# A change to a kernel

A Trainium2 kernel in raw Bass. Each change is traced through the code before it is run; then its result is given, and at the end why.

## The inputs

From the reference program:

~~~python
D_MODEL = 1024
BATCH = 1
SEQ = 256
DEPTH = 1
CHUNK = 64
Q_BLOCK = 128
SB_HEADS = 8
SB_HEAD_DIM = D_MODEL // SB_HEADS
SB_WIDTH = SB_HEADS * SB_HEAD_DIM
RET_HEADS = 4
RET_KEY_DIM = D_MODEL // RET_HEADS
RET_VAL_DIM = D_MODEL // RET_HEADS
RET_QK_WIDTH = RET_HEADS * RET_KEY_DIM
RET_WIDTH = RET_HEADS * RET_VAL_DIM
ROPE_BASE = 10000.0
EPS = 1e-6
SPLIT_SIZES = (SB_WIDTH, SB_WIDTH, SB_WIDTH, SB_WIDTH,
               RET_QK_WIDTH, RET_QK_WIDTH, RET_WIDTH, RET_WIDTH,
               D_MODEL, D_MODEL)
IN_COLS = sum(SPLIT_SIZES)
SPLIT_POINTS = tuple(int(v) for v in np.cumsum(SPLIT_SIZES)[:-1])
MLA_HEADS = 8
QK_NOPE = 64
QK_ROPE = 32
QK_HEAD = QK_NOPE + QK_ROPE
V_HEAD = 64
Q_LORA = 256
KV_LORA = 128
ROPE_THETA = 10000.0
RWKV_HEADS = 8
RWKV_HEAD = 64
RWKV_DIM = RWKV_HEADS * RWKV_HEAD
DECAY_LORA = 64
AAA_LORA = 64
GATE_LORA = 128
GN_EPS = 64e-5
PEER_HEADS = 8
N_KEYS = 128
N_EXPERTS = N_KEYS * N_KEYS
D_KEY = 256
HALF_KEY = D_KEY // 2
TOPK = 16
def setup_inputs(seed=0):
    out = dict(first_inputs(seed))
    for name, value in second_inputs(seed + 1).items():
        if name != "x":
            out[name + "_2"] = value
    return out
def setup_inputs(seed=0):
    import zlib
    import numpy as np
    out = dict(_drawn_inputs(seed))
    spreads = {}
    factors = {'b_merge': 8.0,
     'sb_q_gain': 8.0,
     'sb_k_gain': 8.0,
     'ret_out_gain': 3.529,
     'norm_mix_2': 5.083,
     'q_a_norm_2': 64.0,
     'w_uq_2': 17.644,
     'kv_a_norm_2': 64.0,
     'q_norm_2': 64.0,
     'k_norm_2': 64.0,
     'w_decay_up_2': 64.0,
     'w_aaa_up_2': 3.545,
     'aaa_base_2': 5.002,
     'k_k_2': 64.0,
     'k_a_2': 7.525,
     'r_k_2': 4.091,
     'ln_x_w_2': 64.0,
     'ln_x_b_2': 200.0,
     'norm_ffn_2': 39.168,
     'w_ukv_2': 5.022,
     'w_o_mla_2': 4.987,
     'decay_base_2': 8.0,
     'w_query_2': 8.0,
     'sub_keys1_2': 8.0,
     'sub_keys2_2': 8.0,
     'expert_down_2': 8.0,
     'expert_up_2': 8.0}
    for name, (base, spread) in spreads.items():
        noise = np.random.default_rng([zlib.crc32(name.encode()), seed]).standard_normal(out[name].shape)
        drawn = base * np.exp(spread * noise) if base else spread * noise
        out[name] = __import__('jax').numpy.asarray(drawn.astype(out[name].dtype))
    for name, factor in factors.items():
        out[name] = (out[name] * factor).astype(out[name].dtype)
    return out
~~~

## The kernel

This version passes the check below. Parts that the changes do not touch are left out, as marked.

~~~python
from contextlib import ExitStack
import numpy as np
import concourse.bass as bass
from concourse import mybir
from concourse.alu_op_type import AluOpType as ALU
F32 = mybir.dt.float32
I32 = mybir.dt.int32
U32 = mybir.dt.uint32
F32R = mybir.dt.float32r
ACT = mybir.ActivationFunctionType
AX = mybir.AxisListType.X
P = 128
S = 256
TT = S // P
# ... lines 15 to 22 left out
RH, RN = 8, 64
RD = RH * RN
# ... lines 25 to 30 left out
HALF = [slice(0, 64), slice(64, 128)]
T01, T1 = slice(0, 2 * P), slice(2 * P, 3 * P)
def constants():
# ... lines 34 to 51 left out
    first = {k: np.asarray(v, np.float32) for k, v in c.items()}
    w = np.arange(RN)[None, :]
    sl = s % RN
    rate = -np.exp(-0.5)
    same = s // RN == t // RN
    c = {"upto": rate * ((s <= t) & same), "below": rate * ((s < t) & same),
         "ends": rate * np.stack([r // RN == 0, r // RN == 1], 1),
# ... lines 59 to 69 left out
    return first, second
def pack(tables):
    at, where = 0, {}
# ... lines 73 to 78 left out
        self.used, self.at = [0] * 8, {}
    def use(self, key, b):
        assert key not in self.at, key
        self.at[key] = (b, self.used[b])
# ... lines 83 to 94 left out
def program(nc, ctx, I, out):
# ... lines 96 to 138 left out
    shifted, lora_in, ones_set = sem("shifted"), sem("lora_in"), sem("ones_set")
    kk_raw, kk_squared, kk_summed, kk_rooted = (
        sem("kk_raw"), sem("kk_squared"), sem("kk_summed"), sem("kk_rooted"))
    kk_ready, bonus_raw, bonus_ready = sem("kk_ready"), sem("bonus_raw"), sem("bonus_ready")
    decay_up, keys_decayed = sem("decay_up"), sem("keys_decayed")
    chains_ready = sem("chains_ready")
    gates2_ready, blocks_masked, level_masked = sem("gates2_ready"), sem("blocks_masked"), sem("level_masked")
# ... lines 146 to 164 left out
    def fill(key, b):
        b, n = psum.use(key, b)
        if n:
            pe.wait_ge(free[b], n)
        return bank[b]
    def filled(key):
        return full[psum.at[key][0]]
    def emptied(key):
        return free[psum.at[key][0]]
    def held(eng, key):
        b, n = psum.at[key]
        eng.wait_ge(full[b], n + 1)
        return bank[b]
    def clear(eng, key):
        b, n = psum.at[key]
        eng.wait_ge(free[b], n + 1)
    side_next, block_next = [0], [0]
    def side(key):
        side_next[0] += 1
        return fill(key, 4 + (side_next[0] - 1) % 4)
# ... lines 185 to 200 left out
    def table(name):
        src, where = (I["first"], I["first_at"]) if name in I["first_at"] else (I["second"], I["second_at"])
        at, n = where[name]
# ... lines 204 to 234 left out
    def tiles_of(x):
        return [x[:, t, k * P:(k + 1) * P] for t in range(TT) for k in range(x.shape[2] // P)]
# ... lines 237 to 285 left out
    strict, incl, id64, a0 = (carve(n, RN) for n in ("strict", "incl", "id64", "a0"))
    levels = carve("levels", 6 * RN)
# ... lines 288 to 327 left out
    RW = carve("RW", TT, 3 * RD + 256)
    beta, kappa = carve("beta", TT, RD), carve("kappa", TT, RD)
    arT = carve("arT", 4, 2, S)
    betaT, kappaT = carve("betaT", 4, S), carve("kappaT", 4, S)
# ... lines 332 to 335 left out
    sg, a_, kk, kx = (carve(n, TT, RD) for n in ("sg", "a", "kk", "kx"))
# ... lines 337 to 339 left out
    states = carve("states", 4, 4, RN)
    U = hT_flat[:, TT * RD:].rearrange("p (t n) -> p t n", t=TT)
    r_, k_, v_ = (RW[:, :, j * RD:(j + 1) * RD] for j in range(3))
    y = P2[:, :, MLA_IN:MLA_IN + RD]
    g_ = P2[:, :, MLA_IN + RD:MLA_IN + 2 * RD]
    NM = P2[:, :, MLA_IN + 2 * RD:MLA_IN + 3 * RD]
    rho = NM
    NMv = NM.rearrange("p t (h n) -> p t h n", h=RH)
    vh = v_.rearrange("p t (h n) -> p t h n", h=RH)
    cursor[0] = temps
    AT, BT, D1, D2, XI, YI, T1_ = (carve(n, TT, RH, RN) for n in ("AT", "BT", "D1", "D2", "XI", "YI", "T1_"))
# ... lines 351 to 353 left out
    odds = [range(q, RH, 2) for q in range(2)]
    ks, bonus, ys = stat[:, 64:80], stat[:, 80:96], stat[:, 96:112]
    ksv, ysv, bonus_h = (x.rearrange("p (t h) -> p t h", t=TT) for x in (ks, ys, bonus))
# ... lines 357 to 360 left out
    def by_head(x):
        return x.rearrange("p t (h d) -> p t h d", h=RH)
    def each(x):
        return x.unsqueeze(3).broadcast_to([P, TT, RH, RN])
    def mask(x, n=RH):
        return x.unsqueeze(1).broadcast_to([P, n, RN])
    def chunk(t, cp):
        return slice((2 * t + cp) * RN, (2 * t + cp + 1) * RN)
# ... lines 369 to 388 left out
    for j, at in enumerate((4 * 4 * D, 5 * 4 * D, 0, 4 * D)):
# ... lines 390 to 400 left out
    HALVES, PAIRS = 4, 2
    cursor[0] = gelu_at + 4 * KEPT * S
    iota, tokens = carve("iota_keys", P), carve("tokens", TT)
    keys, keysT = carve("keys", 2, P), carve("keysT", 2, P)
    qT, sc = carve("qT", 2 * PEER_H, S), carve("sc", TH, 2, N_KEYS)
    peer_tmp = carve("peer_tmp", TT, D)
    s_now, s_rest = carve("s_now", HALVES, N_KEYS), carve("s_rest", HALVES, N_KEYS)
    best, which = carve("best", HALVES, TOPK), carve("which", HALVES, TOPK, dt=U32)
    cand, cand_rest = carve("cand", PAIRS, TOPK, TOPK), carve("cand_rest", PAIRS, TOPK * TOPK)
    best_sum, which_sum = carve("best_sum", PAIRS, TOPK), carve("which_sum", PAIRS, TOPK, dt=U32)
    TP = TT * PAIRS
    top_v, top_at = carve("top_v", TP, TOPK), carve("top_at", TP, TOPK, dt=U32)
    top_key = carve("top_key", TP, 2, TOPK, dt=U32)
    gate_norm = carve("gate_norm", TP)
    rank_u, rank = carve("rank_u", 2, TP, TOPK, dt=U32), carve("rank", 2, TP, TOPK)
    key_of, sel_key = carve("key_of", 2, TP, TOPK), carve("sel_key", 2, TP, TOPK)
# ... lines 417 to 424 stand in the diff
    def pe_turn(tag, tiles, size=4):
        for k in range(len(tiles) // size):
            pe_turn_bank(tag, tiles, k, size)
    def pe_features(tag, tmp, base, t):
        pe.wait_ge(normed, base + t + 1)
        for k in range(0, KT, 4):
            b = fill((tag, t, k // 4), 4 + 2 * t + k // 4)
            for n in range(4):
                m = pe.transpose(b[:, n * P:(n + 1) * P], tmp[:, t, (k + n) * P:(k + n + 1) * P], ident)
            m.then_inc(filled((tag, t, k // 4)), 1)
    def pe_sums(key, lhs, w, t, aside=None):
        b = block_next[0]
        block_next[0] = (b + 1) % 4
        sums = fill(key, b)[:, 0:w.shape[2]]
        for k in range(w.shape[1]):
            if aside and k == 5:
# ... lines 441 to 444 left out
    def pe_three(o, lhs, lhs_high, rhs, rhs_high, start, stop):
        pe.matmul(o, lhsT=lhs_high.bitcast(F32R), rhs=rhs_high.bitcast(F32R), start=start, stop=False,
                  skip_group_check=True)
        pe.matmul(o, lhsT=lhs_high.bitcast(F32R), rhs=rhs.bitcast(F32R), start=False, stop=False,
                  skip_group_check=True)
        return pe.matmul(o, lhsT=lhs.bitcast(F32R), rhs=rhs_high.bitcast(F32R), start=False, stop=stop,
                         skip_group_check=True)
    def pe_halves(name, hi, lo, t, halves):
        i = chunk_at[name]
        key = (*name, 0, t)
        if key not in psum.at:
            b = block_next[0]
            block_next[0] = (b + 1) % 4
            fill(key, b)
        sums = bank[psum.at[key][0]]
        for half in halves:
            h = 2 * i + half
            pe.wait_ge(w_low_made, h)
            for k in range(KT // 2):
                at = (slice(None), half * KT // 2 + k, slice(t * P, (t + 1) * P))
# ... lines 465 to 478 left out
    def pe_first_half():
        pe.wait_ge(half_in[0], 16)
        for t in range(TT):
            b = block_next[0]
            block_next[0] = (b + 1) % 4
            sums = fill(("in", 0, 0, t), b)
            for k in (0, 1):
                clear(pe, ("h1", t, k))
            for k in range(KT // 2):
                m = pe.matmul(sums, lhsT=h_raw[t][:, k, :], rhs=half_view(0)[:, k, :], start=(k == 0), stop=False,
                              skip_group_check=True)
        m.then_inc(half_done, 1)
    def pe_ada_row(r, b):
        row = fill(("ada", r), b)[0:1, :]
# ... lines 493 to 498 left out
    def pe_sb_turn(i, j):
        b = fill(("sbT", i, j), 4 + j)
# ... lines 501 to 505 left out
    def pe_sb_score(i, j):
        z, q, k = fill(("sbz", i, j), 6 + j), sb_T[j][:, 0, :], sb_T[j][:, 1, :]
        clear(pe, ("sbT", i, j))
        pe.matmul(z[:, T01], lhsT=k[:, 0:P], rhs=q, start=True, stop=False, skip_group_check=True)
        pe.matmul(z[:, T1], lhsT=k[:, P:], rhs=q[:, P:], start=False, stop=False,
                  skip_group_check=True).then_inc(filled(("sbz", i, j)), 1)
    def pe_sb_keep(i, j):
        z = fill(("sbk", i, j), 6 + j)
        pe.matmul(z[:, T01], lhsT=negtri, rhs=sb_p[j][:, T01], start=False, stop=False, skip_group_check=True)
        pe.matmul(z[:, P:2 * P], lhsT=negones, rhs=sb_p[j][:, T1], start=False, stop=False, skip_group_check=True)
        pe.matmul(z[:, T1], lhsT=negtri, rhs=sb_p[j][:, T1], start=False, stop=True,
                  skip_group_check=True).then_inc(filled(("sbk", i, j)), 1)
    def pe_sb_weigh(i, j):
        o, w = fill(("sbo", i, j), 6 + j), sb_w[j]
# ... lines 520 to 524 left out
    def pe_ret_turn(i, j):
        pe.wait_ge(ret_rotated, 2 * i + j + 1)
        for qk in range(2):
            b = fill(("retT", i, j, qk), 4 + 2 * j + qk)
# ... lines 529 to 532 left out
    def pe_ret_score(i, j):
        z, q, k = fill(("retz", i, j), 4 + 2 * j), ret_T[j][:, 0], ret_T[j][:, 1]
        clear(pe, ("retT", i, j, 1))
        for h in range(2):
            pe.matmul(z[:, T01], lhsT=k[:, h, 0:P], rhs=q[:, h, :], start=(h == 0), stop=False, skip_group_check=True)
            m = pe.matmul(z[:, T1], lhsT=k[:, h, P:], rhs=q[:, h, P:], start=False, stop=(h == 1), skip_group_check=True)
        m.then_inc(filled(("retz", i, j)), 1)
    def pe_ret_weigh(i, j):
        o, w = fill(("reto", i, j), 5 + 2 * j), ret_w[j]
# ... lines 542 to 546 left out
    def pe_first_block():
# ... lines 548 to 551 left out
        for x in range(40):
# ... lines 553 to 564 left out
            if x == 39:
                for j in range(2):
                    clear(pe, ("sbo", 3, j))
                pe_turn("oaT", tiles_of(P1[:, :, G_, :]))
# ... lines 569 to 577 left out
    def pe_merge():
        b = side(("modT",))
        pe.wait_ge(mod_in, 64)
        pe.transpose(b[:, 0:48], mod_rows[0:48, :], ident[0:48, 0:48]).then_inc(filled(("modT",)), 1)
        for c in range(2):
            for t in range(TT):
# ... lines 584 to 586 left out
                if c and t:
                    pe_halves(("sb", 1), oa_hi, oa_lo, 1, (0,))
                    pe.wait_ge(ret_done, 1)
                    pe_turn("obT", tiles_of(ret_o))
# ... lines 591 to 593 left out
        for c in range(2):
            for t in range(TT):
# ... lines 596 to 598 left out
                if c and t:
                    for k, n in ((0, 1), (2, 2)):
                        pe.wait_ge(merged_half, n)
                        pe_turn_bank("mT", tiles_of(merged1), k)
                    pe_halves(("ret", 1), h_hi, h_lo, 1, (0,))
                    pe.wait_ge(merged_half, 3)
                    pe_turn_bank("mT", tiles_of(merged1), 1)
# ... lines 606 to 612 left out
        pe_turn_bank("mT", tiles_of(merged1), 3)
# ... lines 614 to 619 left out
    def pe_mla_turn(i, j):
        b = fill(("mlaT", i, j), 4 + j)
# ... lines 622 to 626 left out
    def pe_mla_score(i, j):
        z, T = fill(("mlaz", i, j), 4 + j), mla_T[j][0:QH].rearrange("p a n -> p (a n)")
# ... lines 629 to 631 left out
    def pe_mla_keys(i, j):
        b = fill(("mlak", i, j), 4 + j)
# ... lines 634 to 637 left out
    def pe_mla_weigh(i, j):
        o, w = fill(("mlao", i, j), 4 + j), mla_s[j]
# ... lines 640 to 643 left out
    def pe_mla():
# ... lines 645 to 651 left out
        pe_turn("latT", tiles_of(lat), size=3)
# ... lines 653 to 679 left out
        pe_turn("omT", tiles_of(om))
    def pe_rwkv():
        for j, n in ((3, 256), (1, CW), (0, CW), (2, CW)):
            for t in range(TT):
                clear(pe, ("rw", j, 0, t))
                b = side(("shift", j, t))
                at = slice(MLA_IN + j * CW, MLA_IN + j * CW + n)
# ... lines 687 to 692 left out
        for t in range(TT):
            b, x = side(("ldT", t)), RW[:, t, 3 * RD:]
# ... lines 695 to 698 left out
        for w in range(2):
            for t in range(TT):
                if w == 0:
                    clear(pe, ("ldT", t))
                tok = slice(t * P, (t + 1) * P)
                pe.matmul(side(("low", t, w)), lhsT=ldT[0:65, w, tok], rhs=lora[0:65, w, :], start=True,
                          stop=True).then_inc(filled(("low", t, w)), 1)
        for t in range(TT):
            clear(pe, ("low", t, 0))
            pe.matmul(side(("upto", t)), lhsT=upto, rhs=sg[:, t, :], start=True,
                      stop=True).then_inc(filled(("upto", t)), 1)
            pe.matmul(side(("below", t)), lhsT=below, rhs=sg[:, t, :], start=True,
                      stop=True).then_inc(filled(("below", t)), 1)
        b = side(("gend",))
        for p in range(4):
            for t in range(TT):
                m = pe.matmul(b[:, 4 * p + 2 * t:4 * p + 2 * t + 2], lhsT=sg[:, t, p * P:(p + 1) * P], rhs=ends,
                              start=True, stop=True)
        m.then_inc(filled(("gend",)), 1)
        for t in range(TT):
            pe.matmul(side(("gateup", t)), lhsT=gdT[:, t * P:(t + 1) * P], rhs=w_gate, start=True,
                      stop=True).then_inc(filled(("gateup", t)), 1)
        for n, (tag, x) in enumerate((("alphaT", alpha), ("rhoT", rho), ("kappaT", kappa), ("betaT", beta))):
# ... lines 722 to 728 stand in the diff
            pe_pairs("ab", betaT, t, (2 * t, 2 * t + 1))
            for q in range(2):
                b = fill(("xi", t, q), 4 + 2 * t + q)
                for h in odds[q]:
                    for cp in range(2):
                        m = pe.matmul(b[HALF[cp], h // 2 * RN:(h // 2 + 1) * RN],
                                      lhsT=arT[HALF[q], h // 2, 0, chunk(t, cp)],
                                      rhs=betaT[HALF[q], h // 2, chunk(t, cp)], start=True, stop=True)
# ... lines 737 to 743 stand in the diff
            for h in odds[q]:
                for cp in range(2):
                    o = b[HALF[cp], h // 2 * P:h // 2 * P + P].rearrange("p (a n) -> p a n", a=2)
# ... lines 747 to 779 stand in the diff
        side_next[0] = 0
        for t in range(TT):
            b = side(("bv", t))
            for h in range(RH):
                for rows in HALF:
                    m = pe.matmul(b[rows, h * RN:(h + 1) * RN], lhsT=BT[rows, t, h, :], rhs=vh[rows, t, h, :],
                                  start=True, stop=True)
            m.then_inc(filled(("bv", t)), 1)
            for cp in range(2):
                b = side(("w", t, cp))
                for h in range(RH):
                    m = pe.matmul(b[HALF[h % 2], h // 2 * RN:(h // 2 + 1) * RN],
                                  lhsT=alpha[HALF[cp], t, h * RN:(h + 1) * RN], rhs=YI[HALF[cp], t, h, :],
                                  start=True, stop=True)
                m.then_inc(filled(("w", t, cp)), 1)
            b = side(("u0", t))
            clear(pe, ("bv", t))
            for h in range(RH):
                for rows in HALF:
                    m = pe.matmul(b[rows, h * RN:(h + 1) * RN], lhsT=YI[rows, t, h, :], rhs=T1_[rows, t, h, :],
                                  start=True, stop=True)
            m.then_inc(filled(("u0", t)), 1)
        for t in range(TT):
            for cp in range(2):
                clear(pe, ("w", t, cp))
        for c in range(4):
            t, rows = c // 2, HALF[c % 2]
            for q in range(2):
                b = side(("ws", c, q))
                pe.wait_ge(state_ready, c + 1)
                for h in odds[q]:
                    m = pe.matmul(b[rows, h // 2 * RN:(h // 2 + 1) * RN], lhsT=WT[HALF[q], h // 2, chunk(t, c % 2)],
                                  rhs=states[HALF[q], c, h // 2, :], start=True, stop=True)
                m.then_inc(filled(("ws", c, q)), 1)
# ... lines 814 to 845 stand in the diff
        for part in range(2):
            for t in range(TT):
                pe_block(("o_mla",), omT, t, part, 2)
        pe.wait_ge(y_done, 1)
        pe_turn("yT", tiles_of(y))
        for k in range(2):
            clear(pe, ("yT", k))
        for part in range(2):
            for t in range(TT):
                pe_block(("o_rwkv",), yT, t, part, 2)
        pe.wait_ge(merged_half, 8)
        pe_turn("m2T", tiles_of(merged2))
        for k in range(4):
            clear(pe, ("m2T", k))
        pe_block(("out2", 0), hT, 0)
        pe_block(("out2", 1), hT, 0)
# ... lines 862 to 864 left out
    def pe_query():
# ... lines 866 to 869 left out
        b = fill(("keysT",), 4)
# ... lines 871 to 882 left out
    def pe_query_tokens(half, aside=None):
        name = ("query", 0)
        w, tok = chunk_view(name), slice(half * P, (half + 1) * P)
# ... lines 886 to 889 left out
        sums = fill((*name, 0, half), b)
# ... lines 891 to 898 left out
    def pe_query_whole(c, aside):
# ... lines 900 to 902 left out
        for t in range(2):
            b = block_next[0]
            block_next[0] = (b + 1) % 4
            sums = fill((*name, 0, t), b).rearrange("p (a n) -> p a n", a=2)
# ... lines 907 to 914 left out
    def pe_query_split(c):
        name = ("query", c)
        lo, hi = q_low[c - 2], q_high[c - 2]
        for half in range(2):
# ... lines 919 to 921 left out
            for t in range(2):
                if half == 0:
                    b = block_next[0]
                    block_next[0] = (b + 1) % 4
                    fill((*name, 0, t), b)
                sums = bank[psum.at[(*name, 0, t)][0]].rearrange("p (a n) -> p a n", a=2)
                for k2 in range(2):
                    for k in range(4 * half, 4 * half + 4):
                        at = (slice(None), k, slice((2 * t + k2) * P, (2 * t + k2 + 1) * P))
# ... lines 931 to 938 left out
    def pe_score(c, t):
# ... lines 940 to 946 left out
        b = side(("score", c, t))
# ... lines 948 to 953 left out
    def pe_tile_turn(n):
        pe.wait_ge(down_in[n % 3], 16 * (n // 3 + 1))
        for k4 in range(2):
            b = fill(("turn", n, k4), turn_banks[n % 3][k4])
# ... lines 958 to 960 left out
    def pe_tile_down(n):
        b = fill(("down", n), 6 + n % 2)[:, 0:S]
# ... lines 963 to 968 left out
    def pe_up_part(p, b):
        t, at = b // 2, slice(b % 2 * CW, (b % 2 + 1) * CW)
# ... lines 971 to 984 left out
    def pe_experts():
# ... lines 986 to 991 left out
        for b in range(4):
            fill(("acc", b), b)
# ... lines 994 to 1005 left out
    def v_turn(tag, dst, n, size=4):
        for k in range(0, n, 2):
            b = held(v, (tag, k))
            v.tensor_copy(dst(k * size, size), b[:, 0:size * P].rearrange("p (k n) -> p k n", k=size)
                          ).then_inc(emptied((tag, k)), 1)
    def by_tile(dst, n):
        return lambda k, c: dst[:, k % n:k % n + c, (k // n) * P:(k // n + 1) * P]
    def v_rstd(dst, sums, count):
        v.wait_ge(count[0], count[1])
        v_own.settle(v.reciprocal(dst, sums))
# ... lines 1016 to 1029 left out
    def v_take(key, dst):
        b = held(v, key)
        v.tensor_copy(dst, b[:, 0:dst.shape[1]]).then_inc(emptied(key), 1)
# ... lines 1033 to 1063 left out
    def v_high(dst, src):
        return v.tensor_copy(dst.bitcast(F32R), src)
    def v_low(dst, src, high):
        return v.tensor_tensor(dst.bitcast(F32R), src, high, ALU.subtract)
# ... lines 1068 to 1070 left out
    def v_turn_split(tag, hi, lo, n, banks=range(4)):
        for m, k in enumerate(banks):
            b = held(v, (tag, k))
            at = (slice(None), slice(k % 2 * 4, k % 2 * 4 + 4), slice(k // 2 * P, (k // 2 + 1) * P))
# ... lines 1075 to 1137 left out
    def v_first_block():
# ... lines 1139 to 1147 left out
        for t in range(TT):
            for k in range(2):
                v.wait_ge(h_rounded, 2 * t + k + 1)
                at = (slice(None), slice(4 * k, 4 * k + 4), slice(t * P, (t + 1) * P))
# ... lines 1152 to 1196 left out
    def v_gated(name, part, t, gate, to, merged, aside, count):
        at = slice(part * CW, (part + 1) * CW)
# ... lines 1199 to 1213 left out
    def v_merge():
# ... lines 1215 to 1259 left out
        for c in range(2):
            at = slice(c * CW, (c + 1) * CW)
# ... lines 1262 to 1304 left out
    def v_rope(dst, x, heads):
# ... lines 1306 to 1318 left out
        v.tensor_copy(dst[:, :, :, 0:R], p)
        v_own.settle(v.tensor_copy(dst[:, :, :, R:], q))
# ... lines 1321 to 1329 left out
    def v_mla_score(i, j):
# ... lines 1331 to 1333 left out
        for t, at in enumerate((slice(0, P), slice(P, 3 * P))):
# ... lines 1335 to 1346 left out
    def v_mla():
# ... lines 1348 to 1355 left out
        v_turn("latT", by_tile(latT, 3), 2, 3)
# ... lines 1357 to 1375 left out
        for dst, src, f, x, n, at in ((qh, Qv, 0, q_gain[:, 0:NOPE], NOPE, 0), (qh, Qv, 1, q_gain[:, NOPE:], ROPE, NOPE),
                                      (kh, KVv, 2, k_gain[:, 0:NOPE], NOPE, 0)):
            d = dst[:, :, :, at:at + n]
# ... lines 1379 to 1407 left out
        v_turn("omT", by_tile(omT, 4), 2)
    def v_rwkv():
# ... lines 1410 to 1414 left out
        for j, n in ((3, 256), (1, CW), (0, CW), (2, CW)):
            for t in range(TT):
                b = held(v, ("shift", j, t))
                v.tensor_tensor(RW[:, t, j * CW:j * CW + n], b[:, 0:n], mu[:, j * CW:j * CW + n],
                                ALU.mult).then_inc(emptied(("shift", j, t)), 1)
            if j == 0:
                v.wait_ge(shifted, 4)
                v.tensor_tensor(kk, k_, both(vec["k_k_2"]), ALU.mult).then_inc(kk_raw, 1)
        for t in range(TT):
            b = held(v, ("ldT", t))
            v.tensor_copy(ldT[0:64, :, t * P:(t + 1) * P], b[0:64, 0:2 * P].rearrange("p (w n) -> p w n", w=2))
            v.tensor_copy(gdT[:, t * P:(t + 1) * P], b[:, 2 * P:3 * P]).then_inc(emptied(("ldT", t)), 1)
        v.wait_ge(kk_squared, 1)
        v.tensor_reduce(ksv, by_head(alpha), AX, ALU.add).then_inc(kk_summed, 1)
        v.wait_ge(kk_rooted, 1)
        v_own.settle(v.tensor_scalar(ks, ks, 1e-12, None, ALU.max))
        v_own.settle(v.reciprocal(ks, ks))
        v.tensor_tensor(by_head(kk), by_head(kk), each(ksv), ALU.mult).then_inc(kk_ready, 1)
        for t in range(TT):
            clear(v, ("low", t, 1))
        v_own.settle(v.scalar_tensor_tensor(kx, a_, -1.0, both(vec["k_a_2"]), ALU.add, ALU.mult))
        v_own.settle(v.scalar_tensor_tensor(kx, kx, 1.0, k_, ALU.add, ALU.mult))
        for t in range(TT):
            clear(v, ("below", t))
        v.wait_ge(kk_ready, 1)
        v.tensor_tensor(alpha, alpha, kk, ALU.mult).then_inc(chains_ready, 1)
        v.wait_ge(decay_up, 2)
        v.tensor_tensor(rho, rho, r_, ALU.mult).then_inc(chains_ready, 1)
        for t in range(TT):
            clear(v, ("upto", t))
# ... lines 1445 to 1454 stand in the diff
            for q in range(2):
                o = held(v, ("ab", t, q)).rearrange("p (h a n) -> p h a n", h=4, a=2)
                m = v.tensor_tensor(AT[:, t, q:RH:2, :], o[:, :, 0, :], mask(strict, 4), ALU.mult)
            v_own.settle(m)
            for q in range(2):
                b = held(v, ("xi", t, q))
                v.tensor_tensor(XI[:, t, q:RH:2, :], b[:, 0:4 * RN].rearrange("p (h n) -> p h n", h=4),
                                mask(a0, 4), ALU.mult).then_inc(emptied(("xi", t, q)), 1)
            v_own.settle(v.tensor_tensor(YI[:, t], AT[:, t], mask(levels[:, 0:RN]), ALU.mult))
            clear(v, ("xi", t, 1))
# ... lines 1465 to 1471 stand in the diff
    def v_kb(t):
        for q in range(2):
            o = held(v, ("kb", t, q)).rearrange("p (h a n) -> p h a n", h=4, a=2)
            v.tensor_tensor(BT[:, t, q:RH:2, :], o[:, :, 0, :], mask(strict, 4), ALU.mult)
# ... lines 1476 to 1489 stand in the diff
            if i == 3:
                v.wait_ge(bonus_raw, 2)
                v.tensor_reduce(bonus_h, by_head(y), AX, ALU.add).then_inc(bonus_ready, 1)
            for t in range(TT):
                for tag, dst in (("x", XI), ("y", YI))[i // 4:]:
# ... lines 1495 to 1500 stand in the diff
                b = held(v, ("w", t, cp))
                v.tensor_copy(WT[:, :, chunk(t, cp)], b[:, 0:4 * RN].rearrange("p (a n) -> p a n", a=4)
                              ).then_inc(emptied(("w", t, cp)), 1)
        v.memset(states[:, 0], 0.0).then_inc(state_ready, 1)
        clear(v, ("u0", 1))
        for c in range(4):
            t, rows = c // 2, HALF[c % 2]
            for q in range(2):
                b = held(v, ("ws", c, q))
                uq, u0q = (x[rows, t, :].rearrange("p (h n) -> p h n", h=RH)[:, q:RH:2, :] for x in (U, u0))
                v.tensor_tensor(uq, u0q, b[rows, 0:4 * RN].rearrange("p (h n) -> p h n", h=4),
                                ALU.subtract).then_inc(emptied(("ws", c, q)), 1)
            if c == 3:
                break
            b = held(v, ("s", c))
            v.tensor_tensor(states[:, c + 1], b[:, 0:4 * RN].rearrange("p (a n) -> p a n", a=4), states[:, c],
                            ALU.add).then_inc(emptied(("s", c)), 1)
            clear(v, ("s", c))
            v.tensor_tensor(states[:, c + 1], states[:, c + 1], Gend[:, :, c:c + 1].broadcast_to([P, 4, RN]),
                            ALU.mult).then_inc(state_ready, 1)
            v.wait_ge(state_ready, c + 2)
        for t in range(TT):
            clear(v, ("yd", t))
            for q in range(2):
                b = held(v, ("ys", t, q))
                yq = by_head(y)[:, t, q:RH:2, :]
                v.tensor_tensor(yq, yq, b[:, 0:4 * RN].rearrange("p (h n) -> p h n", h=4),
                                ALU.add).then_inc(emptied(("ys", t, q)), 1)
        for q in range(2):
            clear(v, ("ys", 1, q))
    def v_mix():
        v_own.settle(v.tensor_reduce(ysv, by_head(y), AX, ALU.add))
        v_own.settle(v.tensor_scalar(ys, ys, -1.0 / RN, None, ALU.mult))
# ... lines 1534 to 1536 left out
        v_rstd(ys, ys, (y_rooted, 1))
# ... lines 1538 to 1541 left out
        v_own.settle(v.tensor_tensor(y, y, v_, ALU.add))
        v.tensor_tensor(y, y, g_, ALU.mult).then_inc(y_done, 1)
        v_turn("yT", by_tile(yT, 4), 2)
# ... lines 1545 to 1551 left out
        v_turn("m2T", by_tile(hT, KT), 4)
        v.wait_ge(gt_in, 16)
        for c in range(2):
            at = slice(c * CW, (c + 1) * CW)
# ... lines 1556 to 1560 left out
        for c in range(2):
            at = slice(c * CW, (c + 1) * CW)
# ... lines 1563 to 1574 left out
    def v_query_low(t):
        tok = slice(t * P, (t + 1) * P)
# ... lines 1577 to 1585 left out
    def v_query_split(n):
        w, at = chunk_view(("query", 2 + n // 2)), slice(4 * (n % 2), 4 * (n % 2) + 4)
# ... lines 1588 to 1602 left out
    def v_top(c, t, part):
# ... lines 1604 to 1620 left out
        else:
            v_eight(range(PAIRS), cand_rest, best_sum, 8)
            v_places(range(PAIRS), best_sum, which_sum, cand_rest)
            rows = slice(PAIRS * t, PAIRS * (t + 1))
# ... lines 1625 to 1634 left out
    def v_picks(c, part, ts=range(TT)):
        n, rows = PAIRS * len(ts), slice(PAIRS * ts.start, PAIRS * ts.stop)
# ... lines 1637 to 1654 left out
        else:
            v_own.settle(v.scalar_tensor_tensor(rank[:, 0, rows], sel_key[:, 0, rows], float(N_KEYS), sel_key[:, 1, rows],
                                                ALU.mult, ALU.add))
            for t in ts:
                own = slice(PAIRS * t, PAIRS * (t + 1))
# ... lines 1660 to 1665 left out
    def v_tile_turn(n):
        for k4 in range(2):
            key, at = ("turn", n, k4), slice(4 * k4, 4 * k4 + 4)
# ... lines 1669 to 1710 left out
    def v_experts():
# ... lines 1712 to 1722 left out
        for t in range(TT):
            for half in range(2):
                at = slice(half * CW, (half + 1) * CW)
# ... lines 1726 to 1728 left out
    v_first_block()
    v_merge()
    v_mla()
    v_rwkv()
    v_invert()
    v_states()
    v_mix()
    v_query()
    v_choose()
    v_experts()
    def a_load(dst, src, count):
        a.dma_start(dst, src, allow_slow_non_contiguous=True).then_inc(count, 16)
    def a_take(key, dst):
        b = held(a, key)
        a.copy(dst, b[:, 0:dst.shape[1]]).then_inc(emptied(key), 1)
    def a_turn(tag, dst, n, size=4):
        for k in range(1, n, 2):
# ... lines 1746 to 1751 stand in the diff
        a.activation(tmp[:, t, :], X[:, t, :], ACT.Square, accum_out=stat[:, t:t + 1]).then_inc(squared, 1)
        a.wait_ge(squared, base + t + 1)
        a_root(stat[:, 2 + t:3 + t], stat[:, t:t + 1], D, 1, rooted)
    def a_ada_store(x):
        if x in row_at:
            r = row_at[x]
            clear(a, ("ada", r))
            a.dma_start(mod_dram[:, mod_at[r]:mod_at[r] + CW], ada_b[r % 2][0:1, :]).then_inc(mod_out[r % 2], 16)
    def a_first_loads():
        for name, ap in (("negtri", negtri), ("negones", negones), ("lt", lt), ("ltbias", ltbias)):
            a_load(ap, table(name), first_in)
        for name, ap in (("cos", cos1), ("sin", sin1)):
            a_load(ap, table(name).rearrange("p (t n) -> p t n", t=TT), first_in)
        a_load(decay, table("decay").rearrange("p (h n) -> p h n", h=RET_H), first_in)
        a_load(sbgain[:, 0:1], I["sb_q_gain"].rearrange("a p -> p a"), first_in)
        a_load(sbgain[:, 1:2], I["sb_k_gain"].rearrange("a p -> p a"), first_in)
# ... lines 1768 to 1780 left out
        for n, (at, g) in enumerate(((0, 0), (16, 3))):
# ... lines 1782 to 1797 left out
    def a_ret_turn(i, j):
        b = held(a, ("retT", i, j, 1))
        a.copy(ret_T[j][:, 1, :, :], b.rearrange("p (h n) -> p h n", h=2)).then_inc(emptied(("retT", i, j, 1)), 1)
    def a_ret_weigh(i, j):
        o = held(a, ("reto", i, j))
        h = 2 * i + j
        a.copy(P1[:, :, RQ, h * RET_D:(h + 1) * RET_D], o.rearrange("p (t d) -> p t d", t=TT)
               ).then_inc(emptied(("reto", i, j)), 1)
    def a_split(h):
# ... lines 1807 to 1810 left out
        a.copy(w_hi[w_high_at[h]].bitcast(F32R), half_view(h)).then_inc(w_high, 1)
    def a_turn_split(tag, hi, banks=range(4)):
        for k in banks:
            b = held(a, (tag, k))
            at = (slice(None), slice(k % 2 * 4, k % 2 * 4 + 4), slice(k // 2 * P, (k // 2 + 1) * P))
            a.copy(hi[at].bitcast(F32R), b.rearrange("p (k n) -> p k n", k=4)).then_inc(turn_high, 1)
    def a_first_block():
# ... lines 1818 to 1822 left out
        for t in range(TT):
            for k in range(2):
                clear(a, ("h1", t, k))
                at = (slice(None), slice(4 * k, 4 * k + 4), slice(t * P, (t + 1) * P))
                a.copy(h_hi[at].bitcast(F32R), h_raw[t][:, 4 * k:4 * k + 4, :]).then_inc(h_rounded, 1)
# ... lines 1828 to 1936 left out
    def a_mla_turn(i, j):
        if j % 2 == 0:
            b = held(a, ("mlaT", i, j))
            a.copy(mla_T[j][0:QH].rearrange("p a n -> p (a n)"), b[0:QH, :]).then_inc(emptied(("mlaT", i, j)), 1)
    def a_mla_score(i, j):
        for t, at in enumerate((slice(0, P), slice(P, 3 * P))):
# ... lines 1943 to 1945 left out
    def a_mla_keys(i, j):
        if j % 2:
            b = held(a, ("mlak", i, j))
            a.copy(mla_s[j], b[:, 0:3 * P]).then_inc(emptied(("mlak", i, j)), 1)
    def a_mla():
# ... lines 1951 to 1960 left out
        a_turn("latT", by_tile(latT, 3), 2, 3)
# ... lines 1962 to 1987 left out
        a_turn("omT", by_tile(omT, 4), 2)
    def a_rwkv():
        a.wait_ge(shifted, 2)
        a.activation(RW[:, :, 3 * RD:3 * RD + 64], RW[:, :, 3 * RD:3 * RD + 64], ACT.Tanh)
        a.activation(RW[:, :, 3 * RD + 128:], RW[:, :, 3 * RD + 128:], ACT.Sigmoid).then_inc(lora_in, 1)
        a.wait_ge(kk_raw, 1)
        a.activation(alpha, kk, ACT.Square).then_inc(kk_squared, 1)
        a.wait_ge(kk_summed, 1)
        a.activation(ks, ks, ACT.Sqrt).then_inc(kk_rooted, 1)
        for w, dst in ((0, sg), (1, a_)):
            for t in range(TT):
                b = held(a, ("low", t, w))
                a.activation(dst[:, t, :], b, ACT.Sigmoid).then_inc(emptied(("low", t, w)), 1)
        a.wait_ge(shifted, 8)
        for t in range(TT):
            b = held(a, ("upto", t))
            a.activation(rho[:, t, :], b, ACT.Exp).then_inc(decay_up, 1)
            a.activation(beta[:, t, :], b, ACT.Exp, scale=-1.0).then_inc(emptied(("upto", t)), 1)
            b = held(a, ("below", t))
            a.activation(alpha[:, t, :], b, ACT.Exp).then_inc(emptied(("below", t)), 1)
        b = held(a, ("gend",))
# ... lines 2009 to 2016 stand in the diff
        for t in range(TT):
            x = P2[:, t, GATES:]
            a.activation(x, x, ACT.Sigmoid).then_inc(gates2_ready, 1)
    def a_states():
        for i in range(5):
            for t in range(TT):
                a_take(("n", i, t), T1_[:, t].rearrange("p h n -> p (h n)"))
        for t in range(TT):
            a_take(("bv", t), T1_[:, t].rearrange("p h n -> p (h n)"))
            b = held(a, ("u0", t))
            a.mul(u0[:, t, :], b, -1.0).then_inc(emptied(("u0", t)), 1)
        a.wait_ge(bonus_ready, 1)
        for t in range(TT):
            a_take(("yd", t), y[:, t, :])
    def a_mix():
        a.wait_ge(late_out, 16 * 4)
# ... lines 2033 to 2036 left out
        a_root(ys, ys, RN, 2, y_rooted)
        a_turn("yT", by_tile(yT, 4), 2)
# ... lines 2039 to 2043 left out
        a_turn("m2T", by_tile(hT, KT), 4)
# ... lines 2045 to 2049 left out
    def a_query_features(t):
        tok = slice(t * P, (t + 1) * P)
# ... lines 2052 to 2058 left out
        a.copy(hT_high[:, :, tok].bitcast(F32R), h_query[:, :, tok]).then_inc(h_high_ready, 1)
    def a_query_split(n):
        at = slice(4 * (n % 2), 4 * (n % 2) + 4)
        a.wait_ge(half_in[n], 16 * (SPLIT // 2 + 1))
        a.copy(q_high[n // 2][:, at, :].bitcast(F32R), chunk_view(("query", 2 + n // 2))[:, at, :]).then_inc(w_high, 1)
    def a_query_copy(c, t):
        b = held(a, ("query", c, 0, t))
        if c:
            a.copy(qT[:, 4 * c + 2 * t:4 * c + 2 * t + 2, :], b.rearrange("p (a n) -> p a n", a=2)
                   ).then_inc(emptied(("query", c, 0, t)), 1)
        else:
            a.copy(qT[:, 0:4, t * P:(t + 1) * P], b.rearrange("p (a n) -> p a n", a=4)).then_inc(emptied(("query", 0, 0, t)), 1)
    def a_score_copy(c, t):
        b = held(a, ("score", c, t))
        a.copy(sc[:, 4 * c + 2 * t:4 * c + 2 * t + 2], b.rearrange("p (h a n) -> p h a n", h=2, a=2)
# ... lines 2074 to 2110 left out
    def a_tile_turn(n):
        if n > 2:
            held(a, ("down", n - 3))
        for k4 in range(2):
            key, at = ("turn", n, k4), slice(4 * k4, 4 * k4 + 4)
            b = held(a, key).rearrange("p (k n) -> p k n", k=4)
            a.copy(dT_high[n % 3][:, at, :].bitcast(F32R), b).then_inc(down_high, 1)
# ... lines 2118 to 2120 left out
    def a_split_up(p):
# ... lines 2122 to 2126 left out
        a.copy(up_hi[p % 4].bitcast(F32R), up_tile[p % 4]).then_inc(up_high, 1)
    def a_weigh(p):
# ... lines 2129 to 2131 left out
        a.copy(A_high[p % 4].bitcast(F32R), G[:, p, :]).then_inc(a_high_made, 1)
# ... lines 2133 to 2183 left out
    def g_rwkv():
        g.wait_ge(x_added, 2)
        g.wait_ge(third_in, 16 * 7)
        for j, n in ((3, 256), (1, CW), (0, CW), (2, CW)):
            for t in range(TT):
                clear(g, ("shift", j, t))
                x = RW[:, t, j * CW:j * CW + n]
                g.tensor_tensor(x, x, P2[:, t, MLA_IN + j * CW:MLA_IN + j * CW + n], ALU.add).then_inc(shifted, 1)
# ... lines 2192 to 2194 left out
        g.tensor_tensor(by_head(v_), by_head(v_), each(bonus_h), ALU.mult).then_inc(bonus_v, 1)
# ... lines 2196 to 2232 left out
    def s_halves():
        for h in range(2 * SPLIT):
# ... lines 2235 to 2237 left out
            rows = slice(h % 2 * D // 2, (h % 2 + 1) * D // 2)
# ... lines 2239 to 2249 left out
    def s_chunks():
        for i, (name, w, c0, n) in enumerate(chunks):
# ... lines 2252 to 2263 left out
            if name in (("query", 2), ("query", 3)):
                for half in range(2):
                    rows, n = slice(half * D // 2, (half + 1) * D // 2), 2 * (name[1] - 2) + half
# ... lines 2267 to 2288 left out
    def s_experts():
# ... lines 2290 to 2311 left out
        for t in range(TT):
            for half in range(2):
                at = slice(half * CW, (half + 1) * CW)
# ... lines 2315 to 2321 left out
def kernel(**inputs):
# ... lines 2323 to 2325 left out
    arrays, I = {}, {}
    def give(name, a):
        arrays[f"in_{name}_dram"] = a
        I[name] = nc.dram_tensor(f"in_{name}_dram", a.shape, mybir.dt.from_np(a.dtype), kind="ExternalInput").ap()
    for name in inputs:
        give(name, np.ascontiguousarray(inputs[name]))
    for name, tables in zip(("first", "second"), constants()):
# ... lines 2333 to 2339 left out
~~~

## The check

Each version is built for the chip and then run in the instruction-level simulator with its race detector on. The run must end, and the outputs must be finite and agree with the reference within bounds. A version can fail by a data race, a semaphore race, a deadlock, NaN or inf, wrong values, a read of memory that it has not written, or a refusal by the build. The simulator fills memory that was never written with NaN and refuses most reads of bytes that still belong to an earlier tile.

## Change 1, to the kernel above

~~~diff
--- before.py
+++ after.py
@@ -417,8 +417,8 @@
     eq = [carve(f"eq{x}", TP, TOPK, TOPK) for x in range(2)]
     cursor[0] = gelu_at
     X_back, gt_back, scaled = carve("X_back", TT, D), carve("gt_back", D), carve("scaled", TT, D)
-    def pe_turn_bank(tag, tiles, k, size=4):
-        b = fill((tag, k), 4 + k % 4)
+    def pe_turn_bank(tag, tiles, k, size=4, first=0):
+        b = fill((tag, k), 4 + (first + k) % 4)
         for n in range(size):
             m = pe.transpose(b[:, n * P:(n + 1) * P], tiles[k * size + n], ident)
         m.then_inc(filled((tag, k)), 1)
@@ -722,7 +722,8 @@
             pe.wait_ge(chains_ready, (1, 2, 2, 3)[n])
             if tag == "kappaT":
                 pe.wait_ge(keys_decayed, 1)
-            pe_turn(tag, tiles_of(x))
+            for k in range(2):
+                pe_turn_bank(tag, tiles_of(x), k, first=2 * (n % 2))
         for t in range(TT):
             for tag in ("alphaT", "rhoT", "betaT"):
                 clear(pe, (tag, t))
@@ -737,7 +738,6 @@
                 m.then_inc(filled(("xi", t, q)), 1)
         for t in range(TT):
             clear(pe, ("kappaT", t))
-        pe_pairs("kb", kappaT, 0, (6, 7))
     def pe_pairs(tag, src, t, banks):
         for q in range(2):
             b = fill((tag, t, q), banks[q])
@@ -747,33 +747,41 @@
                     m = pe.matmul(o, lhsT=src[HALF[q], h // 2, chunk(t, cp)],
                                   rhs=arT[HALF[q], h // 2, :, chunk(t, cp)], start=True, stop=True)
             m.then_inc(filled((tag, t, q)), 1)
+    def pe_level_n(i, t):
+        b = fill(("n", i, t), 4 + t)
+        pe.wait_ge(level_masked, 2 * i + t + 1)
+        if i:
+            clear(pe, ("x", i - 1, t))
+            clear(pe, ("y", i - 1, t))
+        for h in range(RH):
+            for rows in HALF:
+                m = pe.matmul(b[rows, h * RN:(h + 1) * RN], lhsT=NMv[rows, t, h, :],
+                              rhs=XI[rows, t, h, :], start=True, stop=True)
+        m.then_inc(filled(("n", i, t)), 1)
+    def pe_level_xy(i, t):
+        bx, by = fill(("x", i, t), 2 * t) if i < 4 else None, fill(("y", i, t), 2 * t + 1)
+        clear(pe, ("n", i, t))
+        for h in range(RH):
+            for rows in HALF:
+                at = slice(h * RN, (h + 1) * RN)
+                if i < 4:
+                    mx = pe.matmul(bx[rows, at], lhsT=YI[rows, t, h, :], rhs=T1_[rows, t, h, :], start=True, stop=True)
+                my = pe.matmul(by[rows, at], lhsT=T1_[rows, t, h, :], rhs=YI[rows, t, h, :], start=True, stop=True)
+        if i < 4:
+            mx.then_inc(filled(("x", i, t)), 1)
+        my.then_inc(filled(("y", i, t)), 1)
     def pe_invert():
-        for i in range(5):
-            for t in range(TT):
-                b = fill(("n", i, t), 4 + t)
-                pe.wait_ge(level_masked, 2 * i + t + 1)
-                if i:
-                    clear(pe, ("x", i - 1, t))
-                    clear(pe, ("y", i - 1, t))
-                for h in range(RH):
-                    for rows in HALF:
-                        m = pe.matmul(b[rows, h * RN:(h + 1) * RN], lhsT=NMv[rows, t, h, :],
-                                      rhs=XI[rows, t, h, :], start=True, stop=True)
-                m.then_inc(filled(("n", i, t)), 1)
-            if i == 0:
-                pe_pairs("kb", kappaT, 1, (6, 7))
-            for t in range(TT):
-                bx, by = fill(("x", i, t), t) if i < 4 else None, fill(("y", i, t), 2 + t)
-                clear(pe, ("n", i, t))
-                for h in range(RH):
-                    for rows in HALF:
-                        at = slice(h * RN, (h + 1) * RN)
-                        if i < 4:
-                            mx = pe.matmul(bx[rows, at], lhsT=YI[rows, t, h, :], rhs=T1_[rows, t, h, :], start=True, stop=True)
-                        my = pe.matmul(by[rows, at], lhsT=T1_[rows, t, h, :], rhs=YI[rows, t, h, :], start=True, stop=True)
-                if i < 4:
-                    mx.then_inc(filled(("x", i, t)), 1)
-                my.then_inc(filled(("y", i, t)), 1)
+        pe_level_n(0, 0)
+        pe_level_xy(0, 0)
+        pe_level_n(0, 1)
+        pe_pairs("kb", kappaT, 0, (6, 7))
+        pe_level_xy(0, 1)
+        pe_pairs("kb", kappaT, 1, (6, 7))
+        for i in range(1, 5):
+            for t in range(TT):
+                pe_level_n(i, t)
+            for t in range(TT):
+                pe_level_xy(i, t)
         for t in range(TT):
             clear(pe, ("y", 4, t))
     def pe_states():
@@ -814,32 +822,42 @@
             if c == 3:
                 break
             b = side(("s", c))
+            o = [b[HALF[h % 2], h // 2 * RN:(h // 2 + 1) * RN] for h in range(RH)]
+            at = [slice(h * RN, (h + 1) * RN) for h in range(RH)]
+            for h in range(RH):
+                pe.matmul(o[h], lhsT=kappa[rows, t, at[h]], rhs=v_[rows, t, at[h]], start=(h < 2), stop=False,
+                          skip_group_check=True)
             for q in range(2):
                 clear(pe, ("ws", c, q))
             for h in range(RH):
-                o = b[HALF[h % 2], h // 2 * RN:(h // 2 + 1) * RN]
-                at = slice(h * RN, (h + 1) * RN)
-                pe.matmul(o, lhsT=kappa[rows, t, at], rhs=v_[rows, t, at], start=True, stop=False)
-                m = pe.matmul(o, lhsT=beta[rows, t, at], rhs=U[rows, t, at], start=False, stop=True)
+                m = pe.matmul(o[h], lhsT=beta[rows, t, at[h]], rhs=U[rows, t, at[h]], start=False, stop=(h > 5),
+                              skip_group_check=True)
             m.then_inc(filled(("s", c)), 1)
+            if c == 1:
+                pe_inner(0)
+            if c == 2:
+                pe_outer(0)
         for q in range(2):
             clear(pe, ("ws", 3, q))
-        for t in range(TT):
-            b = side(("yd", t))
-            for h in range(RH):
-                for rows in HALF:
-                    at = slice(h * RN, (h + 1) * RN)
-                    pe.matmul(b[rows, at], lhsT=D1[rows, t, h, :], rhs=U[rows, t, at], start=True, stop=False)
-                    m = pe.matmul(b[rows, at], lhsT=D2[rows, t, h, :], rhs=v_[rows, t, at], start=False, stop=True)
-            m.then_inc(filled(("yd", t)), 1)
-            for q in range(2):
-                b = side(("ys", t, q))
-                for h in odds[q]:
-                    for cp in range(2):
-                        m = pe.matmul(b[HALF[cp], h // 2 * RN:(h // 2 + 1) * RN],
-                                      lhsT=arT[HALF[q], h // 2, 1, chunk(t, cp)],
-                                      rhs=states[HALF[q], 2 * t + cp, h // 2, :], start=True, stop=True)
-                m.then_inc(filled(("ys", t, q)), 1)
+        pe_inner(1)
+        pe_outer(1)
+    def pe_inner(t):
+        b = side(("yd", t))
+        for h in range(RH):
+            for rows in HALF:
+                at = slice(h * RN, (h + 1) * RN)
+                pe.matmul(b[rows, at], lhsT=D1[rows, t, h, :], rhs=U[rows, t, at], start=True, stop=False)
+                m = pe.matmul(b[rows, at], lhsT=D2[rows, t, h, :], rhs=v_[rows, t, at], start=False, stop=True)
+        m.then_inc(filled(("yd", t)), 1)
+    def pe_outer(t):
+        for q in range(2):
+            b = side(("ys", t, q))
+            for h in odds[q]:
+                for cp in range(2):
+                    m = pe.matmul(b[HALF[cp], h // 2 * RN:(h // 2 + 1) * RN],
+                                  lhsT=arT[HALF[q], h // 2, 1, chunk(t, cp)],
+                                  rhs=states[HALF[q], 2 * t + cp, h // 2, :], start=True, stop=True)
+            m.then_inc(filled(("ys", t, q)), 1)
     def pe_mix():
         for k in range(2):
             clear(pe, ("omT", k))
@@ -1445,10 +1463,7 @@
         v.tensor_tensor(kappa, kx, beta, ALU.mult).then_inc(keys_decayed, 1)
         v_own.settle(v.tensor_tensor(a_, a_, kk, ALU.mult))
         v.tensor_tensor(beta, beta, a_, ALU.mult).then_inc(chains_ready, 1)
-        for tag, dst in (("alphaT", arT[:, :, 0, :]), ("rhoT", arT[:, :, 1, :]), ("kappaT", kappaT), ("betaT", betaT)):
-            v_turn(tag, by_tile(dst, 4), 2)
-            if tag == "rhoT":
-                v.tensor_tensor(y, r_, kx, ALU.mult).then_inc(bonus_raw, 1)
+        v_turn("betaT", by_tile(betaT, 4), 2)
         v_ada_row(11)
         clear(v, ("betaT", 1))
         for t in range(TT):
@@ -1465,7 +1480,6 @@
             v.tensor_tensor(XI[:, t], XI[:, t], mask(id64), ALU.add)
             v.tensor_tensor(NMv[:, t], AT[:, t], mask(levels[:, RN:2 * RN]), ALU.mult).then_inc(level_masked, 1)
             v_own.settle(v.tensor_tensor(YI[:, t], YI[:, t], mask(id64), ALU.add))
-        for t in range(TT):
             for q in range(2):
                 o = held(v, ("ab", t, q)).rearrange("p (h a n) -> p h a n", h=4, a=2)
                 v.tensor_tensor(D1[:, t, q:RH:2, :], o[:, :, 1, :], mask(incl, 4), ALU.mult).then_inc(emptied(("ab", t, q)), 1)
@@ -1476,14 +1490,13 @@
             v.tensor_tensor(D2[:, t, q:RH:2, :], o[:, :, 1, :], mask(incl, 4), ALU.mult).then_inc(emptied(("kb", t, q)), 1)
     def v_invert():
         for i in range(5):
-            if i == 0:
-                v_kb(0)
             for t in range(TT if i else 0):
                 held(v, ("n", i - 1, t))
                 v.tensor_tensor(NMv[:, t], AT[:, t], mask(levels[:, (i + 1) * RN:(i + 2) * RN]),
                                 ALU.mult).then_inc(level_masked, 1)
             if i == 1:
                 v_kb(1)
+                v.tensor_tensor(y, r_, kx, ALU.mult).then_inc(bonus_raw, 1)
             if i == 2:
                 v.wait_ge(bonus_raw, 1)
                 v.tensor_tensor(y, y, both(vec["r_k_2"]), ALU.mult).then_inc(bonus_raw, 1)
@@ -1495,6 +1508,8 @@
                     b = held(v, (tag, i, t))
                     d = dst[:, t].rearrange("p h n -> p (h n)")
                     v.tensor_tensor(d, d, b, ALU.add).then_inc(emptied((tag, i, t)), 1)
+                if (i, t) == (0, 0):
+                    v_kb(0)
     def v_states():
         for t in range(TT):
             for cp in range(2):
@@ -1746,6 +1761,9 @@
             b = held(a, (tag, k))
             a.copy(dst(k * size, size), b[:, 0:size * P].rearrange("p (k n) -> p k n", k=size)
                    ).then_inc(emptied((tag, k)), 1)
+    def a_turn_one(tag, dst, k, size=4):
+        b = held(a, (tag, k))
+        a.copy(dst(k * size, size), b[:, 0:size * P].rearrange("p (k n) -> p k n", k=size)).then_inc(emptied((tag, k)), 1)
     def a_root(dst, sums, n, eps_col, count):
         a.activation(dst, sums, ACT.Sqrt, bias=col[:, eps_col:eps_col + 1], scale=1.0 / n).then_inc(count, 1)
     def a_squares(tmp, base, t):
@@ -2009,8 +2027,10 @@
         a.activation(Gend.rearrange("p a c -> p (a c)"), b[:, 0:16], ACT.Exp).then_inc(emptied(("gend",)), 1)
         for t in range(TT):
             a_take(("gateup", t), g_[:, t, :])
-        for tag, dst in (("alphaT", arT[:, :, 0, :]), ("rhoT", arT[:, :, 1, :]), ("kappaT", kappaT), ("betaT", betaT)):
-            a_turn(tag, by_tile(dst, 4), 2)
+        for tag, dst in (("alphaT", arT[:, :, 0, :]), ("rhoT", arT[:, :, 1, :]), ("kappaT", kappaT)):
+            for k in range(2):
+                a_turn_one(tag, by_tile(dst, 4), k)
+        a_turn("betaT", by_tile(betaT, 4), 2)
         for c in range(4):
             for t in range(TT):
                 clear(a, ("gate", c, 0, t))
~~~

### Trace

1. Hunks in order:
   - `pe_turn_bank` gains `first`; bank is `4 + (first + k) % 4`.
   - The four rwkv transposes use `first=2 * (n % 2)`.
   - `pe_pairs("kb", kappaT, 0, (6, 7))` leaves the chain phase.
   - `pe_invert` splits into `pe_level_n` and `pe_level_xy`. x moves to bank 2t and y to 2t+1; the first level is interleaved per t.
   - `pe_states` issues the kappa matmuls before the `ws` clears, with `start=(h < 2)`; `pe_inner`/`pe_outer` move partly into the c loop.
   - Vector loses the alphaT, rhoT and kappaT halves and keeps betaT k=0.
   - D1 masking joins the first t loop. `v_kb(0)` moves after the level-0, t=0 update, and `y = r_*kx` moves to i == 1.
   - ScalarE gains `a_turn_one`, taking both halves of three tags.

2. Transposes. Each operand gives 8 tiles, so k is 0 and 1. Banks are alphaT 4,5; rhoT 6,7; kappaT 4,5; betaT 6,7. Other `pe_turn` callers keep `first=0`. ScalarE drains alpha 0,1; rho 0,1; kappa 0,1; then beta 1 by `range(1, n, 2)`. Vector drains beta 0. Every key has one drain. kappaT's fill waits for alphaT, which ScalarE empties first, so there is no cycle.
   The new copy reads PSUM and writes SBUF on ScalarE, which is legal. Both sides use `by_tile(dst, 4)`, so layouts match.

3. Does Vector lose an order with the removed waits? It later writes `NMv`, the same bytes as `rho`. It first does `held(v, ("ab", t, q))`; PE fills ab only after `clear(pe, (tag, t))` for alphaT, rhoT and betaT. The rho transposes are therefore drained. kappa waits for `keys_decayed` as before, and PE keeps `clear(pe, ("kappaT", t))` before any kb read.

4. Level 0. `pe_level_n(0, 0)` now runs after `level_masked` 1 and `pe_level_xy(0, 0)` follows without waiting for 2. Vector raises `level_masked` on NMv and only afterwards does `YI[:, t] = YI + id64`. Can PE read YI too early?
   The x and y fills use banks 0 and 1, last held by ab(0,0) and ab(0,1). Those are emptied by D1 masking, which now follows `v_own.settle` of the YI add in the same t trip. The fill wait covers YI[0]. For t=1, banks 2 and 3 carry ab(1,0) and ab(1,1), with the same order. With the 2t renumbering and the loop merge, the fill waits still close it.

5. Can the first level deadlock? PE order is n00, x00/y00, n01, kb0, x01/y01, kb1. ScalarE takes n00 then n01. Vector takes x00, y00, kb0, x01, y01, then level 1's masks (which hold n00 and n01), then kb1. PE supplies them in an order that satisfies each. kb1 refills 6,7 after `v_kb(0)`. n00 and n01 wait for xi(0,0) and xi(0,1), emptied in trip t=0; kb0 waits for xi(1,q), emptied in trip t=1. No cycle.

6. Middle and last trips. At i=2, n(2,t) waits `level_masked` 5 + t and clears x(1,t), y(1,t). Vector's mask at i=2 holds n(1,t) before overwriting NMv. At i=4 only y is filled, and `clear(pe, ("y", 4, t))` remains. T1_ is rewritten by ScalarE only after n of the next level, which follows the updates that consumed the previous T1_ reads.

7. State accumulation. h=0 starts on partitions 0-63 and h=1 on 64-127. The Trainium skill's PSUM page says the start clears the bits of the whole bank on the written quadrants, and that a matmul without start overwrites where the bit is clear. So h=2..7 overwrite their disjoint columns, and the eight beta matmuls add afterwards. No second start falls between them in that bank. `stop=(h > 5)` is set on the last matmul of each half; that flag has no effect on silicon. The values hold.
   Early operands kappa and v_ are already complete; U is read only after both `clear(pe, ("ws", c, q))`.

8. Side banks from `side_next[0] = 0`. The first eight take 4..7 twice. Then: ws0 4,5; s0 6; ws1 7,4; s1 5; yd0 6; ws2 7,4; s2 5; ys0 6,7; ws3 4,5; yd1 6; ys1 7,4.
   - yd0 waits for s0, emptied before state 1.
   - ys(0,0) waits for yd0, which ScalarE takes after `bonus_ready`, raised in `v_invert`.
   - yd1 waits for ys(0,0), emptied after Vector's c loop, which needs only ws3, already issued ahead of yd1.
   - ys(1,1) waits for ws(3,0).
   All are reachable, so no hang.

9. Early outputs. `pe_inner(0)` at c == 1 needs U of chunks 0 and 1: both ws clears have been waited for. D1 is covered by the bank 0..3 refills. D2 of t=1 is covered when w(0,1) and u0(0) refill banks 6 and 7. `pe_outer(0)` needs states 0 and 1, covered by `state_ready` at c=1. ScalarE writes y[:, 0] after `bonus_ready`, past the reduction of y; Vector adds to it after `clear(v, ("yd", t))`.

10. The moved `y = r_*kx`. y's later steps keep their waits: `bonus_raw` 1, then 2. r_ is not rewritten meanwhile in the printed lines. Are kx's bytes still there after `v_kb(0)` and `v_kb(1)`?
    kx is carved with `sg, a_, kk, kx`. Later `cursor[0] = temps` rewinds and carves `AT, BT, D1, D2, XI, YI, T1_`, each of the same 1024 elements per partition. If temps is the cursor just before sg, D2 sits exactly on kx. The move would then read masked scores, and directly behind an unsettled D2 write by Vector. The Trainium skill's VectorE page warns that same-engine read after write needs a semaphore; there is no settle between `v_kb(1)` and the multiply. That would be a data race with wrong values behind it.
    The line that sets temps is left out, as are lines 332 to 335 and 337 to 339. The printed lines do not fix the address, so this stays open.

11. `bonus_v` on GpSimd rewrites v_; its wait lies in lines left out. The last v_ read by PE in this phase is still in yd(1), as before, so a wait on that key keeps its meaning.

12. Weighing. The PE and ScalarE reorderings close: YI by the ab emptying, banks by the rotation, accumulation by the has_written rule. The riskiest newly moved read is kx after D2; overlap would make it a race first and wrong values second. No printed line establishes that overlap, and the rest of the change is consistently ordered. The riskiest access that does close is `pe_level_xy(0, 0)` on YI, closed by the bank 0 and 1 fills. The forecast is a narrow pass, with a data race at the moved multiply as the main alternative.

Verdict before the run: it passes the check (chance of passing: 57 in 100).

### Result

The version failed with a data race.

~~~text
RaceCondition: Single-core race (core 0)
READ(kx_174) without proper synchronization with prior op WRITE(D2_181) which is DVE instruction #557, but this READ is only synchronized with DVE instructions through #551.
Prior Instruction I-11868 : DVE TensorTensor out=[dt.float32@D2_181_set+512:[[1024, 128], [128, 4], [1, 64]]] in=[dt.float32@bank6_set+64:[[512, 128], [128, 4], [1, 64]], dt.float32@incl_111_set:[[64, 128], [0, 4], [1, 64]]] op=AluOpType.mult  update:S[bank6_free]++1
Current Instruction I-11872 : DVE TensorTensor out=[dt.float32@P2_104_set+416:[[8512, 128], [4256, 2], [1, 512]]] in=[dt.float32@RW_161_set:[[3584, 128], [1792, 2], [1, 512]], dt.float32@kx_174_set:[[1024, 128], [1, 1024]]] op=AluOpType.mult  update:S[bonus_raw]++1
~~~

## Trying a fix

Step 10 found it: the race is between READ(kx_174) in I-11872 and WRITE(D2_181) in I-11868, the D2 mask in `v_kb(1)`. A settle would only hand over masked scores, so the product must be formed before any D2 write.

~~~diff
--- before.py
+++ after.py
@@ -1465,4 +1465,5 @@
         v.tensor_tensor(beta, beta, a_, ALU.mult).then_inc(chains_ready, 1)
         v_turn("betaT", by_tile(betaT, 4), 2)
+        v.tensor_tensor(y, r_, kx, ALU.mult).then_inc(bonus_raw, 1)
         v_ada_row(11)
         clear(v, ("betaT", 1))
@@ -1497,5 +1498,4 @@
             if i == 1:
                 v_kb(1)
-                v.tensor_tensor(y, r_, kx, ALU.mult).then_inc(bonus_raw, 1)
             if i == 2:
                 v.wait_ge(bonus_raw, 1)
~~~

Vector now reads kx before its first D2 write, while kx is settled, and the wait for betaT implies that the rhoT transposes are done, as before the change. `bonus_raw` still rises once before the wait for 1 at i == 2, so the counts hold. The remaining risk is another fault of the reordered levels or states that this race hid, perhaps in left-out lines; steps 4 to 9 make that the less likely end. Chance of passing: 85 in 100.

The patched version passed the check.

The run confirms that the product formed after `v_turn("betaT", by_tile(betaT, 4), 2)` passes; the patched version was not run on a chip. It cures the fault: kx is read before any D2 write, with no wait added. Given up is only the product's place at i == 1, so that multiply is again ahead of the level phase; the rest of the change stays. The try's "as before the change" is too wide: at that point Vector had waited only for the first rhoT bank, and the product reads neither `rho` nor its transposes.

## Why change 1 failed

The Trainium skill's VectorE page says that the drain between Vector instructions does not make a same-engine read after write safe. Before the change the product stood in the transpose loop, ahead of every `v_kb`, so kx was still alive and no such read existed. A chip would be harmed: even in perfect order the operand is overwritten data.

The trace in hindsight. Step 10 named the pair, the missing settle and the result, and rightly left the address open. Step 12 went wrong: it gave that open overlap too little weight and forecast a pass. The printed code supported the overlap further: `sg, a_, kk, kx` are four equal carves with kx fourth, and D2 is the fourth of the seven equal carves that follow `cursor[0] = temps`. The old code also read kx before every D2 write. The base is not printed, so the overlap was strongly suggested rather than shown, and should have outweighed the rest.

Step 12's "a race first and wrong values second" fits the message. The level order of step 5, the accumulation of step 7 and the bank rotation of step 8 are all kept in the patched version, which passes.

To carry over. When a read moves later, check whether its buffer's carve region has been rewound and rewritten by then under another name; a same-engine wait cannot restore data that is already overwritten.
